# A change to a kernel

A Trainium2 kernel in Tile. Each change is traced through the code before it is run; then its result is given, and at the end why.

## The reference

~~~python
import jax, jax.numpy as jnp
from jax import lax
import numpy as np
D_MODEL = 1024
BATCH = 1
SEQ = 1024
DEPTH = 1
CHUNK = 64
Q_BLOCK = 128
MLA_HEADS = 8
QK_NOPE_DIM = 64
QK_ROPE_DIM = 32
V_HEAD_DIM = 64
Q_LORA_RANK = 384
KV_LORA_RANK = 256
MLA_WIDTH = MLA_HEADS * V_HEAD_DIM
ROPE_THETA = 10000.0
POOL_WINDOWS = (2, 4, 8, 16)
POOL_GROUPS = len(POOL_WINDOWS)
POOL_WIDTH = D_MODEL // 2
POOL_GROUP_DIM = POOL_WIDTH // POOL_GROUPS
N_BRANCHES = 2
EPS = 1e-6
IN_SIZES = (Q_LORA_RANK, KV_LORA_RANK, QK_ROPE_DIM, MLA_WIDTH, POOL_WIDTH, POOL_WIDTH, N_BRANCHES * D_MODEL)
IN_SPLITS = tuple(int(s) for s in np.cumsum(IN_SIZES)[:-1])
IN_TOTAL = int(sum(IN_SIZES))
kernel_name = "hybrid_mla_pool_gated_block"
def rms_norm(x, g):
    xf = x.astype(jnp.float32)
    y = xf * lax.rsqrt(jnp.mean(xf * xf, axis=-1, keepdims=True) + EPS)
    return (y * g.astype(jnp.float32)).astype(x.dtype)
def rope_tables(seq):
    half = QK_ROPE_DIM // 2
    inv_freq = ROPE_THETA ** (-jnp.arange(half, dtype=jnp.float32) / half)
    ang = jnp.arange(seq, dtype=jnp.float32)[:, None] * inv_freq[None, :]
    return jnp.cos(ang), jnp.sin(ang)
def apply_rope(x, cos, sin):
    xf = x.astype(jnp.float32)
    x1, x2 = jnp.split(xf, 2, axis=-1)
    out = jnp.concatenate([x1 * cos - x2 * sin, x1 * sin + x2 * cos], axis=-1)
    return out.astype(x.dtype)
def mla_attention(zq, zkv, zkr, q_norm, w_uq, kv_norm, w_ukv):
    b, s, _ = zq.shape
    cos, sin = rope_tables(s)
    c_q = rms_norm(zq, q_norm)
    q = jnp.einsum('bsr,rhd->bshd', c_q, w_uq)
    q_nope = q[..., :QK_NOPE_DIM]
    q_rope = apply_rope(q[..., QK_NOPE_DIM:], cos[None, :, None, :], sin[None, :, None, :])
    c_kv = rms_norm(zkv, kv_norm)
    kv = jnp.einsum('bsr,rhd->bshd', c_kv, w_ukv)
    k_nope = kv[..., :QK_NOPE_DIM]
    v = kv[..., QK_NOPE_DIM:]
    k_rope = apply_rope(zkr, cos[None], sin[None])
    scale = (QK_NOPE_DIM + QK_ROPE_DIM) ** -0.5
    key_chunk = jnp.arange(s) // CHUNK
    n_blocks = s // Q_BLOCK
    def one_block(i):
        start = i * Q_BLOCK
        qn = lax.dynamic_slice_in_dim(q_nope, start, Q_BLOCK, axis=1)
        qr = lax.dynamic_slice_in_dim(q_rope, start, Q_BLOCK, axis=1)
        sc = (jnp.einsum('bqhd,bkhd->bhqk', qn, k_nope).astype(jnp.float32)
              + jnp.einsum('bqhr,bkr->bhqk', qr, k_rope).astype(jnp.float32)) * scale
        q_chunk = (start + jnp.arange(Q_BLOCK)) // CHUNK
        mask = key_chunk[None, :] <= q_chunk[:, None]
        sc = jnp.where(mask[None, None], sc, -jnp.inf)
        p = jax.nn.softmax(sc, axis=-1).astype(v.dtype)
        return jnp.einsum('bhqk,bkhd->bqhd', p, v)
    o = lax.map(one_block, jnp.arange(n_blocks))
    o = jnp.transpose(o, (1, 0, 2, 3, 4)).reshape(b, s, MLA_WIDTH)
    return o
def multiscale_pool(u, pool_w, pool_scale):
    b, s, _ = u.shape
    uf = u.astype(jnp.float32)
    csum = jnp.cumsum(uf, axis=1)
    t = jnp.arange(s)
    outs = []
    for gi, w in enumerate(POOL_WINDOWS):
        sl = slice(gi * POOL_GROUP_DIM, (gi + 1) * POOL_GROUP_DIM)
        cg = csum[..., sl]
        shifted = jnp.pad(cg, ((0, 0), (w, 0), (0, 0)))[:, :s]
        count = jnp.minimum(t + 1, w).astype(jnp.float32)[None, :, None]
        d = (cg - shifted) / count - uf[..., sl]
        outs.append(jnp.einsum('bsc,cd->bsd', d, pool_w[gi].astype(jnp.float32)))
    y = jnp.concatenate(outs, axis=-1) * pool_scale.astype(jnp.float32)
    return y.astype(u.dtype)
def setup_inputs(seed: int = 0) -> dict:
    key = jax.random.key(seed)
    ks = jax.random.split(key, 14)
    f = jnp.float32
    def nrm(k, shape, fan_in):
        return jax.random.normal(k, shape, f) * (fan_in ** -0.5)
    return {
        "x": jax.random.normal(ks[0], (BATCH, SEQ, D_MODEL), f),
        "norm_in": 1.0 + 0.02 * jax.random.normal(ks[1], (D_MODEL,), f),
        "w_in": nrm(ks[2], (D_MODEL, IN_TOTAL), D_MODEL),
        "q_norm": 1.0 + 0.02 * jax.random.normal(ks[3], (Q_LORA_RANK,), f),
        "w_uq": nrm(ks[4], (Q_LORA_RANK, MLA_HEADS, QK_NOPE_DIM + QK_ROPE_DIM), Q_LORA_RANK),
        "kv_norm": 1.0 + 0.02 * jax.random.normal(ks[5], (KV_LORA_RANK,), f),
        "w_ukv": nrm(ks[6], (KV_LORA_RANK, MLA_HEADS, QK_NOPE_DIM + V_HEAD_DIM), KV_LORA_RANK),
        "pool_w": nrm(ks[7], (POOL_GROUPS, POOL_GROUP_DIM, POOL_GROUP_DIM), POOL_GROUP_DIM),
        "pool_scale": 1.0 + 0.02 * jax.random.normal(ks[8], (POOL_WIDTH,), f),
        "w_branch_attn": nrm(ks[9], (MLA_WIDTH, D_MODEL), MLA_WIDTH),
        "w_branch_pool": nrm(ks[10], (POOL_WIDTH, D_MODEL), POOL_WIDTH),
        "w_out": nrm(ks[11], (D_MODEL, D_MODEL), D_MODEL),
        "norm_final": 1.0 + 0.02 * jax.random.normal(ks[12], (D_MODEL,), f),
    }
def reference(x, norm_in, w_in, q_norm, w_uq, kv_norm, w_ukv, pool_w, pool_scale,
              w_branch_attn, w_branch_pool, w_out, norm_final):
    h = x
    for _ in range(DEPTH):
        hn = rms_norm(h, norm_in)
        z = jnp.einsum('bsd,de->bse', hn, w_in)
        zq, zkv, zkr, g_attn, u_pool, g_pool, g_merge = jnp.split(z, IN_SPLITS, axis=-1)
        y_attn = mla_attention(zq, zkv, zkr, q_norm, w_uq, kv_norm, w_ukv) * jax.nn.silu(g_attn)
        y_pool = multiscale_pool(u_pool, pool_w, pool_scale) * jax.nn.silu(g_pool)
        a = jnp.einsum('bsc,cd->bsd', y_attn, w_branch_attn)
        p = jnp.einsum('bsc,cd->bsd', y_pool, w_branch_pool)
        gate_a, gate_p = jnp.split(jax.nn.sigmoid(g_merge.astype(jnp.float32)).astype(h.dtype), 2, axis=-1)
        merged = gate_a * a + gate_p * p
        h = h + jnp.einsum('bsd,de->bse', merged, w_out)
    return rms_norm(h, norm_final)
_drawn_inputs = setup_inputs
def setup_inputs(seed=0):
    import zlib
    import numpy as np
    out = dict(_drawn_inputs(seed))
    spreads = {}
    factors = {'norm_in': 6.459, 'q_norm': 8.0, 'kv_norm': 8.0, 'pool_scale': 8.0, 'norm_final': 2.891}
    for name, (base, spread) in spreads.items():
        noise = np.random.default_rng([zlib.crc32(name.encode()), seed]).standard_normal(out[name].shape)
        drawn = base * np.exp(spread * noise) if base else spread * noise
        out[name] = __import__('jax').numpy.asarray(drawn.astype(out[name].dtype))
    for name, factor in factors.items():
        out[name] = (out[name] * factor).astype(out[name].dtype)
    return out
~~~

## The kernel

This version passes the check below. Parts that the changes do not touch are left out, as marked.

~~~python
from contextlib import ExitStack
import concourse.bass as bass
import concourse.tile as tile
from concourse import mybir
from concourse._compat import with_exitstack
from concourse.masks import make_identity
F32 = mybir.dt.float32
F32R = mybir.dt.float32r
AF = mybir.ActivationFunctionType
ALU = mybir.AluOpType
AX = mybir.AxisListType
P = 128
T = 1024
D = 1024
EPS = 1e-6
HEADS = 8
QK_DIM = 96
Q_RANK = 384
KV_RANK = 256
N_BG = 4
WARM = 8
SLOTS = {"t": 45, "wr": 1, "wh": 2, "wl": 2, "go": 2, "oa": 2, "s": 2, "p": 2, "o": 1, "f": 1}
PSUM = "spof"
class Buf:
    def __init__(self, make, tag):
        self.make, self.tag, self.real = make, tag, None
        self.writes, self.reads = [], []
        self.users = 0
        self.placed = None
    def get(self):
        if self.real is None:
            self.real = self.make()
        return self.real
class View:
    def __init__(self, buf, p0, p1, c0, c1, conv=()):
        self.buf, self.box, self.conv = buf, (p0, p1, c0, c1), conv
    def __getitem__(self, key):
        p0, p1, c0, c1 = self.box
        ps, cs = key
        a, b, _ = ps.indices(p1 - p0)
        c, d, _ = cs.indices(c1 - c0)
        return View(self.buf, p0 + a, p0 + b, c0 + c, c0 + d, self.conv)
# ... lines 43 to 45 left out
    def via(self, f):
        return View(self.buf, *self.box, self.conv + (f,))
    def f32(self):
        return self.via(lambda a: a.bitcast(F32))
# ... lines 50 to 55 left out
def real(x):
    return x.ap() if isinstance(x, View) else x
# ... lines 58 to 61 left out
class Plan:
    def __init__(self):
        self.ops = []
        self.bufs = {}
    def add(self, eng, emit, cost, reads, writes, nbytes=0):
        op = Op()
        op.eng, op.emit, op.cost, op.bytes = eng, emit, cost, nbytes
# ... lines 69 to 94 left out
    def order(self):
# ... lines 96 to 105 left out
        ready = {e: [] for e in engines}
        at = {e: 0.0 for e in engines}
# ... lines 108 to 115 left out
        while len(done) < total:
            best = None
            for e in engines:
# ... lines 119 to 132 left out
                if able:
                    first = min(a[0] for a in able)
# ... lines 135 to 171 left out
def hybrid_block_kernel(
# ... lines 173 to 182 left out
    w_p: bass.AP,
    w_ba: bass.AP,
    w_bp: bass.AP,
# ... lines 186 to 192 left out
):
# ... lines 194 to 197 left out
    pp = ctx.enter_context(tc.tile_pool(name="pp", bufs=1, space=bass.MemoryType.PSUM))
    plan = Plan()
    uid = [0]
    def buf(tag, cols, dt, name):
        uid[0] += 1
# ... lines 203 to 208 stand in the diff
        return View(b, 0, P, 0, cols)
    def dram(rows, name):
        b = Buf(lambda: tc.dram_tile([rows, T], F32, name=name), None)
        return View(b, 0, rows, 0, T)
    def t32(name):
        return buf("t", T, F32, name)
    def tr(name):
        return buf("t", T, F32R, name)
    def psum(v):
# ... lines 218 to 228 stand in the diff
            for o, a in seq:
                nc.tensor.transpose(real(o), real(a), real(ident))
        plan.add("PE", emit, 109.0 * len(seq), [m[1] for m in seq] + [ident], [m[0] for m in seq])
    def act(o, x, func, scale=1.0, bias=None, acc=None):
        def emit():
            kw = {} if bias is None else {"bias": real(bias)}
            if acc is not None:
                kw["accum_out"] = real(acc)
            nc.scalar.activation(real(o), real(x), func, scale=real(scale), **kw)
        c = 0.8333 * x.n + (52 if psum(x) else 94)
        c += 93 * len(views(scale, bias, acc))
        plan.add("ACT", emit, c, views(x, scale, bias), views(o, acc))
    def acopy(o, x):
        plan.add(
            "ACT",
            lambda: nc.scalar.copy(real(o), real(x)),
            0.8333 * x.n + (52 if psum(x) else 94),
            [x],
            [o],
# ... lines 248 to 254 stand in the diff
        if eng == "POOL":
            c = 1.0 * a.n + 90
        elif psum(a):
            c = 1.0417 * a.n + 68 + 62 * len(views(s1, s2))
        else:
            c = 0.521 * a.n + 68 + 62 * len(views(s1, s2))
        def emit():
            if op1 is None:
                e.tensor_scalar(real(o), real(a), real(s1), None, op0)
            else:
                e.tensor_scalar(real(o), real(a), real(s1), real(s2), op0, op1)
        plan.add(eng, emit, c, views(a, s1, s2), [o])
    def stt(o, a, s, b, op0, op1):
        c = 1.0417 * a.n + 68 + 62 * len(views(s))
        plan.add(
            "DVE",
            lambda: nc.vector.scalar_tensor_tensor(real(o), real(a), real(s), real(b), op0, op1),
            c,
            views(a, s, b),
            [o],
        )
# ... lines 276 to 278 left out
        plan.add("DVE", lambda: nc.vector.tensor_copy(real(o), real(a)), 0.521 * a.n + 68, [a], [o])
# ... lines 280 to 294 left out
    def dma(o, x):
        v = o if isinstance(o, View) else x
        p0, p1, c0, c1 = v.box
        plan.add(
            "SP",
            lambda: nc.sync.dma_start(real(o), real(x)),
            450,
            views(x),
            views(o),
            (p1 - p0) * (c1 - c0) * 4,
        )
    def split(h, l, x, eng="DVE"):
        acopy(h, x)
        tt(l, x, h.f32(), ALU.subtract, eng)
    def split_tile(x):
        h, l = tr("hi"), tr("lo")
        split(h, l, x)
        return h, l
    class Acc:
        def __init__(self, kind):
            if kind == "s":
                t = buf("s", T, F32, "ps")
                self.halves = [t[:, :512], t[:, 512:]]
                self.spans = [(t, 0, T)]
            else:
                self.halves = [buf(c, 512, F32, "pb") for c in kind]
                self.spans = [(t, 512 * i, 512 * i + 512) for i, t in enumerate(self.halves)]
    KINDS = ["s", "s", "pp", "of"]
    kind_at = [0]
    def next_acc():
# ... lines 325 to 337 stand in the diff
    memset(ones, 1.0)
    warm = const(1, F32, "warm")
    act(warm, ones, AF.Square)
    vec = const(17, F32, "vec")
    dma(vec, vecs)
    gin = [vec[:, k : k + 1] for k in range(8)]
    gq = [vec[:, 8 + k : 9 + k] for k in range(3)]
    gkv = [vec[:, 11 + k : 12 + k] for k in range(2)]
    pscale = [vec[:, 13 + k : 14 + k] for k in range(4)]
    plan.add("POOL", lambda: make_identity(nc, real(ident)), 500, [], [ident])
    icount = const(16, F32, "icount")
    eps = const(1, F32, "eps")
    memset(eps, EPS)
    zero = buf("wl", 1024, F32R, "zero")[:, :512]
    plan.add("DVE", lambda: nc.vector.memset(real(zero.f32()), 0.0), 300, [], [zero])
    small = const(256, F32, "small")
    small_at = [0]
    def cell(n=1):
        a = small_at[0]
        small_at[0] += n
        return small[:, a : a + n]
    ring = {}
    def cell_of(tag, n, i):
        if (tag, i % n) not in ring:
            ring[tag, i % n] = cell()
        return ring[tag, i % n]
    kr_d = [dram(32, f"kr_d{i}") for i in range(2)]
# ... lines 365 to 371 stand in the diff
            self.src, self.width, self.run, self.kt = src, width, run, kt
            self.tag = raw_tag[0]
        def load(self):
            if self.src is None:
                return
            self.raw = buf(self.tag, 1024, F32, "wr")
            n = self.kt * self.width
            o = self.raw[:, :n]
            if self.kt > 1:
                o = o.via(lambda a: a.rearrange("p (k c) -> p k c", k=self.kt))
            dma(o, self.src)
        def split(self):
            if self.src is None:
                return
            n = self.kt * self.width
            h = buf("wh", 1024, F32R, "wh")[:, :n]
            l = buf("wl", 1024, F32R, "wl")[:, :n]
            split(h, l, self.raw[:, :n])
            w = self.width
            self.h = [h[:, k * w : k * w + w] for k in range(self.kt)]
            self.l = [l[:, k * w : k * w + w] for k in range(self.kt)]
    class KrItem(Item):
        def split(self):
            t = buf("wh", 1024, F32R, "wh")[:, :512]
            k3 = lambda a: a.rearrange("p (k c) -> p k c", k=8)
            r = self.raw[:, :256].via(k3)
            hi = t.via(lambda a: k3(a)[:, :, 0:32])
            lo = t.via(lambda a: k3(a)[:, :, 32:64])
            acopy(hi, r)
            plan.ops[-1].cost = 310
            tt(lo, r, hi.f32(), ALU.subtract)
            plan.ops[-1].cost = 335
            self.h = [t[:, 64 * k : 64 * k + 64] for k in range(8)]
    items = []
    at = [0]
    def add(src, width, kt, run):
        items.append(Item(src, width, kt, run))
    def step(n=1):
        for _ in range(n):
            i = at[0]
            at[0] += 1
            if i + 1 < len(items):
                items[i + 1].split()
            if i + 2 < len(items):
                items[i + 2].load()
            items[i].run(items[i])
    xs = []
    sums = {}
    def add_square(key, sq):
        if key in sums:
            tt(sums[key], sums[key], sq, ALU.add, "POOL")
        else:
            sums[key] = sq
    pre = buf("f", 512, F32, "pre")
    for _ in range(WARM):
        mms([(pre, zero[:, :P], zero, True, True)])
        plan.ops[-1].cost = 427
    zq_acc = [Acc("s"), Acc("s"), Acc("pp")]
    def start_loads(k):
        w = t32("wq")
        x = t32("x")
        for a in range(0, T, 512 if k == 0 else T):
            b = a + (512 if k == 0 else T)
            dma(x[:, a:b], xT[k][:, a:b])
            if a == 0:
                dma(w[:, :Q_RANK], w_q[k])
        return w, x
    raws = [start_loads(k) for k in range(3)]
# ... lines 440 to 474 stand in the diff
        dma(xt, xr[128 * i : 128 * i + 128, :])
        act(xt, xt, AF.Square, acc=v_tok[:, i : i + 1])
    for j in range(16):
        memset(icount[:, j : j + 1], 1.0 / (j + 1))
    cos, sin = t32("cos"), t32("sin")
    state = {}
    def evac_latent(acc, g, key):
        z, sq = t32("z"), t32("zsq")
        for ps, a, b in acc.spans:
            act(sq[:, a:b], ps, AF.Square)
            ts(z[:, a:b], ps, g, None, ALU.mult)
        add_square(key, sq)
        return z
    def col_sum(key):
        acc = next_acc()
        sq = sums.pop(key)
        mms([(acc.halves[0][:, c : c + 1], sq[:, 128 * c : 128 * c + 128], ones, True, True) for c in range(8)])
        plan.ops[-1].cost = 16 * 107
        return acc.halves[0][:, 0:8]
# ... lines 494 to 497 left out
        acc = next_acc()
# ... lines 499 to 517 left out
        for ps, a, b in facc.spans:
            tt(z[:, a:b], z[:, a:b], ps, ALU.mult)
        return split_tile(z)
    def run_zkv(j):
        def run(it):
            acc = Acc("of") if j == 0 else next_acc()
            if j == 0:
                for c in range(3):
                    zq.append(evac_latent(zq_acc[c], gq[c], "q"))
            prod(acc, it.h, it.l, xs)
            zkv.append(evac_latent(acc, gkv[j], "kv"))
            if j == 0:
                ts(v_tok, v_tok, 1.0 / D, EPS, ALU.mult, ALU.add)
                inv_sqrt(r_tok, v_tok)
            else:
                a = spread(r_tok)
                r = t32("rstd")
                for ps, c, d in a.spans:
                    acopy(r[:, c:d], ps)
                state["r"] = r
                norm_tok("q", QK_DIM / Q_RANK, QK_DIM * EPS)
        return run
    def run_kr(it):
        acc = next_acc()
# ... lines 542 to 548 stand in the diff
            )
        f = spread(f_tok["q"])
        norm_tok("kv", 1.0 / KV_RANK, EPS)
        state["cq"] = [latent(z, f) for z in zq]
        k1, k2 = t32("kr1"), t32("kr2")
        k1, k2 = k1[0:32, :], k2[0:32, :]
        for ps, a, b in acc.spans:
            acopy(k1[:, a:b], ps[32:64, :])
            tt(k1[:, a:b], ps[0:32, :], k1[:, a:b], ALU.add)
        tt(k1, k1, state["r"][0:32, :], ALU.mult)
        shuffle(k2, k1)
        tt(k1, k1, cos[0:32, :], ALU.mult, "POOL")
        tt(k2, k2, sin[0:32, :], ALU.mult)
        tt(k1, k1, k2, ALU.add)
        kh, kl = tr("krh"), tr("krl")
        split(kh[0:32, :], kl[0:32, :], k1)
        dma(kr_d[0], kh[0:32, :].f32())
        dma(kr_d[1], kl[0:32, :].f32())
    gates = []
    def scaled(acc):
        t = t32("g")
        for ps, a, b in acc.spans:
            tt(t[:, a:b], ps, state["r"][:, a:b], ALU.mult)
        return t
    def silu(t):
        s = t32("sig")
        act(s, t, AF.Sigmoid)
        tt(t, t, s, ALU.mult, "POOL")
        return t
    def run_gattn(j):
        def run(it):
            acc = next_acc()
            prod(acc, it.h, it.l, xs)
            if j == 0:
                f = spread(f_tok["kv"])
                state["ckv"] = [latent(z, f) for z in zkv]
            gates.append(silu(scaled(acc)))
        return run
    heads = []
    shared = {}
    def make_slots():
        heads.append({n: tr(n) for n in ("qh", "ql", "kh", "kl")})
    def dress_slots(d):
# ... lines 592 to 597 left out
        dma(d["kh"][64:96, :].f32(), kr_d[0])
        dma(d["kl"][64:96, :].f32(), kr_d[1])
    def load_rope(h):
        d = heads[h % 2]
        j = 32 * (h % 4)
        for x, n in enumerate("hl"):
            dma(d["q" + n][64:96, :].f32(), qr_d[h // 4][x][j : j + 32, :])
    def load_head(h):
# ... lines 606 to 608 left out
        for x, n in enumerate("hl"):
            dma(d["q" + n][0:64, :].f32(), qn_d[p][x][r : r + 64, :])
            dma(d["k" + n][0:64, :].f32(), kn_d[p][x][r : r + 64, :])
    def run_up(p, which, first):
        def run(it):
            acc = next_acc()
            cs = state["cq"] if which == "q" else state["ckv"]
            n = len(cs)
            if first:
# ... lines 618 to 624 stand in the diff
            dst = qn_d if which == "q" else kn_d
            if p == 0:
                if which == "q":
                    make_slots()
                dma(heads[0][which + "h"][0:64, :].f32(), h[0:64, :].f32())
                dma(heads[0][which + "l"][0:64, :].f32(), l[0:64, :].f32())
            r = 64 if p == 0 else 0
            dma(dst[p][0][r:P, :], h[r:P, :].f32())
            dma(dst[p][1][r:P, :], l[r:P, :].f32())
        return run
    def run_rope(t):
        def run(it):
            acc = next_acc()
# ... lines 638 to 644 stand in the diff
            shuffle(b, a)
            tt(a, a, cos, ALU.mult, "POOL")
            tt(b, b, sin, ALU.mult)
            tt(a, a, b, ALU.add)
            h, l = split_tile(a)
            dma(qr_d[t][0], h.f32())
            dma(qr_d[t][1], l.f32())
        return run
    vt = []
    def run_v(j):
        def run(it):
            if j == 0:
                shared["v"] = (it.h, it.l)
            wh, wl = shared["v"]
            c = "pofp"[j % 4]
            ps = buf(c, 512, F32, "pv")
            sl = slice(128 * j, 128 * j + 128)
            seq = []
            for k, (ch, cl) in enumerate(state["ckv"]):
                seq += [(ch[:, sl], wh[k]), (ch[:, sl], wl[k]), (cl[:, sl], wh[k])]
            mms([(ps, a, b, n == 0, n == 5) for n, (a, b) in enumerate(seq)])
            v = tr("v")
            v4 = lambda x: v.via(
                lambda a: a.rearrange("p (h x d) -> p h x d", h=HEADS, x=2)[:, :, x, :]
            )
            pv = ps.via(lambda a: a.rearrange("p (h d) -> p h d", h=HEADS))
            acopy(v4(0), pv)
            tt(v4(1), pv, v4(0).f32(), ALU.subtract)
            vt.append(v)
# ... lines 674 to 676 left out
    items.append(KrItem(w_kr, 32, 8, run_kr))
    for j in range(2):
        add(w_z[2 + j], 128, 8, run_gattn(j))
# ... lines 680 to 689 left out
    for j in range(2, 4):
        add(w_z[2 + j], 128, 8, run_gattn(j))
    n_pre = len(items)
    def run_gate(t):
        def run(it):
            for h in range(2):
                c = slice(512 * h, 512 * h + 512)
                ps = buf("f", 512, F32, "pf")
# ... lines 698 to 706 stand in the diff
                tt(g, ps, state["r"][:, c], ALU.mult)
                dma(gate_d[t][:, c], g)
        return run
# ... lines 710 to 722 stand in the diff
            prod(acc, it.h, it.l, xs)
# ... lines 724 to 739 stand in the diff
            while sh < w:
                nxt = t32("win")
                tt(nxt[:, sh:], cur[:, sh:], cur[:, : T - sh], ALU.add, "POOL")
                vcopy(nxt[:, :sh], cur[:, :sh])
# ... lines 744 to 796 stand in the diff
    raw_tag[0] = "t"
    for t in range(8):
        add(w_ba[t], 128, 4, run_branch_a(t))
# ... lines 800 to 817 stand in the diff
    items[0].split()
    items[1].load()
    step(n_pre)
    dress_slots(heads[0])
# ... lines 822 to 824 left out
    big = [t32("pr") for _ in range(5)]
    pr_of = {7: (0, 0), 6: (1, 0), 0: (1, 896), 5: (2, 0), 1: (2, 768), 4: (3, 0), 2: (3, 640), 3: (4, 0)}
    count = [0]
    for h in range(HEADS):
# ... lines 829 to 831 left out
        for qr in range(4):
            prs = []
            for i in (2 * qr, 2 * qr + 1):
                nk = 128 * (i + 1)
                ps = buf("s", T, F32, "sc")
                q = slice(128 * i, 128 * i + 128)
# ... lines 838 to 858 left out
            for g in range(qr + 1):
                ps = buf("p", 512, F32, "pt")
                seq, parts = [], []
# ... lines 862 to 870 left out
                pt = tr("pT")
                split(pt[:, :n], pt[:, 512 : 512 + n], ps[:, :n])
                mms(
# ... lines 874 to 885 left out
            a = buf("oa", 256, F32, "oa")
            r, c = (0, 64) if h % 2 == 0 else (64, 0)
            acopy(a[r : r + 64, :], o[c : c + 64, :256])
            tt(a[r : r + 64, :], o[r : r + 64, :256], a[r : r + 64, :], ALU.add)
            y = gates[h // 2][r : r + 64, 256 * qr : 256 * qr + 256]
# ... lines 891 to 897 stand in the diff
        sl = slice(128 * i, 128 * i + 128)
        res = t32("res")
        dma(res, xr[sl, :])
        last = i == 7
        cuts = [0, 512, 768, T] if last else [0, 512, T]
        tags = "pps" if last else "pp" if i % 2 else "of"
        ss, st = cell(3), cell()
        junk = t32("junk")
        spans = list(zip(cuts, cuts[1:]))
        for n, (a, b) in enumerate(spans):
            c = slice(a, b)
            ps = buf(tags[n], T if tags[n] == "s" else 512, F32, "po")[:, : b - a]
            for k in range(8):
                mh, ml = merged[k]
                wh, wl = wo[k]
                mms(
                    [
                        (ps, mh[:, sl], wh[:, c], k == 0, False),
                        (ps, mh[:, sl], wl[:, c], False, False),
                        (ps, ml[:, sl], wh[:, c], False, k == 7),
# ... lines 918 to 1003 left out
~~~

## The check

Each version is built for the chip and then run in the instruction-level simulator with its race detector on. The run must end, and the outputs must be finite and agree with the reference within bounds. A version can fail by a data race, a semaphore race, a deadlock, NaN or inf, wrong values, a read of memory that it has not written, or a refusal by the build. The simulator fills memory that was never written with NaN and refuses most reads of bytes that still belong to an earlier tile. Tile gives a tile its slot at its first write; tiles of one tag take their slots in the order in which the code first writes them, while other ready work may be reordered; a deadlock over slots is found when the kernel is built.

## Change 1, to the kernel above

~~~diff
--- before.py
+++ after.py
@@ -203,6 +203,7 @@
         nm = f"{name}_{uid[0]}"
         pool = pp if tag in PSUM else tp
         b = Buf(lambda: pool.tile([P, cols], dt, tag=tag, bufs=SLOTS[tag], name=nm), tag)
+        b.nm = name
         return View(b, 0, P, 0, cols)
     def const(cols, dt, name):
         b = Buf(lambda: cp.tile([P, cols], dt, name=name), None)
@@ -218,11 +219,12 @@
         return isinstance(v, View) and v.buf.tag is not None and v.buf.tag in PSUM
     def views(*xs):
         return [x for x in xs if isinstance(x, View)]
-    def mms(seq):
+    def mms(seq, onto=False):
         def emit():
+            kw = {"skip_group_check": True} if onto else {}
             for o, a, b, s, e in seq:
-                nc.tensor.matmul(real(o), real(a), real(b), start=s, stop=e)
-        cost = sum(max(107.0, 2.5 + b.n / 2.4) for _, _, b, _, _ in seq)
+                nc.tensor.matmul(real(o), real(a), real(b), start=s, stop=e, **kw)
+        cost = sum(max(60.0, 13.0 + b.n / 2.4) for _, _, b, _, _ in seq)
         plan.add("PE", emit, cost, [x for m in seq for x in m[1:3]], [m[0] for m in seq])
     def transposes(seq):
         def emit():
@@ -248,7 +250,7 @@
         )
     def tt(o, a, b, op, eng="DVE"):
         e = nc.vector if eng == "DVE" else nc.gpsimd
-        c = 1.0417 * a.n + 68 if eng == "DVE" else 2.105 * a.n + 150
+        c = 1.2 * a.n + 70 if eng == "DVE" else 2.7 * a.n + 150
         plan.add(eng, lambda: e.tensor_tensor(real(o), real(a), real(b), op), c, [a, b], [o])
     def ts(o, a, s1, s2, op0, op1=None, eng="DVE"):
         e = nc.vector if eng == "DVE" else nc.gpsimd
@@ -325,13 +327,15 @@
         k = KINDS[kind_at[0] % 4]
         kind_at[0] += 1
         return Acc(k)
-    def prod(acc, wh, wl, xs):
-        n = len(xs)
-        for k, (xh, xl) in enumerate(xs):
+    def halves(hl):
+        return [tuple((v[:, :512], v[:, 512:]) for v in pair) for pair in hl]
+    def prod(acc, wh, wl, mov):
+        n = len(mov)
+        for k, (xh, xl) in enumerate(mov):
             seq = []
             for a, b, f, l in ((wh, xh, k == 0, False), (wh, xl, False, False), (wl, xh, False, k == n - 1)):
                 for h in range(2):
-                    seq.append((acc.halves[h], a[k], b[:, 512 * h : 512 * h + 512], f, l))
+                    seq.append((acc.halves[h], a[k], b[h], f, l))
             mms(seq)
     ident = const(P, F32, "ident")
     ones = const(1, F32, "ones")
@@ -365,7 +369,11 @@
     qr_d = [[dram(P, f"qr_d{t}{i}") for i in range(2)] for t in range(2)]
     qn_d = [[dram(P, f"qn_d{p}{i}") for i in range(2)] for p in range(4)]
     kn_d = [[dram(P, f"kn_d{p}{i}") for i in range(2)] for p in range(4)]
-    gate_d = [dram(P, f"gate_d{t}") for t in range(N_BG)]
+    gate_d = [dram(P, f"gate_d{t}") for t in range(16)]
+    gp_d = [dram(P, f"gp_d{t}") for t in range(4)]
+    d_d = [dram(P, f"d_d{t}") for t in range(4)]
+    y_d = [dram(P, f"y_d{t}") for t in range(4)]
+    ma_d = [dram(P, f"ma_d{t}") for t in range(8)]
     raw_tag = ["wr"]
     class Item:
         def __init__(self, src, width, kt, run):
@@ -440,35 +448,30 @@
     for k in range(8):
         w, x = raws[k]
         wh, wl = buf("wh", 1024, F32R, "wqh"), buf("wl", 1024, F32R, "wql")
-        h, l = tr("xh"), tr("xl")
-        step_n = 512 if k == 0 else T
+        xa, xb = tr("xa"), tr("xb")
+        if k < 4:
+            xs.append(((xa[:, :512], xb[:, :512]), (xa[:, 512:], xb[:, 512:])))
+            step_n = 512
+        else:
+            xs.append(((xa[:, :512], xa[:, 512:]), (xb[:, :512], xb[:, 512:])))
+            step_n = T
         for a in range(0, T, step_n):
             c = slice(a, a + step_n)
-            act(h[:, c], x[:, c], AF.Copy, scale=gin[k])
+            h, l = (xs[k][0][a // 512], xs[k][1][a // 512]) if k < 4 else (xa, xb)
+            act(h, x[:, c], AF.Copy, scale=gin[k])
             if a == 0:
                 if k == 0:
                     vcopy(wh[:, :Q_RANK], w[:, :Q_RANK])
                     tt(wl[:, :Q_RANK], w[:, :Q_RANK], wh[:, :Q_RANK].f32(), ALU.subtract)
                 else:
                     split(wh[:, :Q_RANK], wl[:, :Q_RANK], w[:, :Q_RANK])
-            stt(l[:, c], x[:, c], gin[k], h[:, c].f32(), ALU.mult, ALU.subtract)
-        xs.append((h, l))
+            stt(l, x[:, c], gin[k], h.f32(), ALU.mult, ALU.subtract)
         if k + 3 < 8:
             raws.append(start_loads(k + 3))
+        h, l = xs[k]
         for a, b, f, e in ((wh, h, k == 0, False), (wh, l, False, False), (wl, h, False, k == 7)):
             for hf in range(2):
-                mms(
-                    [
-                        (
-                            zq_acc[c].halves[hf],
-                            a[:, 128 * c : 128 * c + 128],
-                            b[:, 512 * hf : 512 * hf + 512],
-                            f,
-                            e,
-                        )
-                        for c in range(3)
-                    ]
-                )
+                mms([(zq_acc[c].halves[hf], a[:, 128 * c : 128 * c + 128], b[hf], f, e) for c in range(3)])
     v_tok, r_tok = cell(8), cell(8)
     for i in range(8):
         xt = t32("xt")
@@ -542,7 +545,7 @@
         for k, (xh, xl) in enumerate(xs):
             mms(
                 [
-                    (acc.halves[h][:64, :], it.h[k], b[:, 512 * h : 512 * h + 512], k == 0 and j == 0, k == 7 and j == 1)
+                    (acc.halves[h][:64, :], it.h[k], b[h], k == 0 and j == 0, k == 7 and j == 1)
                     for j, b in enumerate((xh, xl))
                     for h in range(2)
                 ]
@@ -618,7 +621,7 @@
                 shared[which] = (it.h, it.l)
             wh, wl = shared[which]
             o = n * (p if which == "k" else p % 2)
-            prod(acc, wh[o : o + n], wl[o : o + n], cs)
+            prod(acc, wh[o : o + n], wl[o : o + n], halves(cs))
             h, l = tr("uh"), tr("ul")
             for ps, a, b in acc.spans:
                 split(h[:, a:b], l[:, a:b], ps)
@@ -638,7 +641,7 @@
             if t == 0:
                 shared["r"] = (it.h, it.l)
             wh, wl = shared["r"]
-            prod(acc, wh[3 * t : 3 * t + 3], wl[3 * t : 3 * t + 3], state["cq"])
+            prod(acc, wh[3 * t : 3 * t + 3], wl[3 * t : 3 * t + 3], halves(state["cq"]))
             a, b = t32("ra"), t32("rb")
             for ps, c, d in acc.spans:
                 acopy(a[:, c:d], ps)
@@ -698,9 +701,9 @@
                 for k, (xh, xl) in enumerate(xs):
                     mms(
                         [
-                            (ps, it.h[k], xh[:, c], k == 0, False),
-                            (ps, it.h[k], xl[:, c], False, False),
-                            (ps, it.l[k], xh[:, c], False, k == 7),
+                            (ps, it.h[k], xh[h], k == 0, False),
+                            (ps, it.h[k], xl[h], False, False),
+                            (ps, it.l[k], xh[h], False, k == 7),
                         ]
                     )
                 g = buf("go", 512, F32, "go")
@@ -710,13 +713,145 @@
     for t in range(N_BG):
         add(w_z[14 + t], 128, 8, run_gate(t))
     ys = []
-    ds = [None] * 4
-    gpool = [None] * 4
     yp = [None] * 4
-    m_a = [None] * 8
     merged = [None] * 8
     wo = [None] * 8
     gl = {}
+    B = {
+        "b11": [(xs[k][0][0], xs[k][1][0]) for k in range(4)],
+        "b21": [(xs[4 + k][0][0], xs[4 + k][1][0]) for k in range(4)],
+        "b22": [(xs[4 + k][0][1], xs[4 + k][1][1]) for k in range(4)],
+    }
+    lft, rgt = slice(0, 512), slice(512, T)
+    x_again = {}
+    def load_x(k):
+        a, b = t32("xa"), t32("xb")
+        dma(a, xT[k])
+        dma(b, xT[4 + k])
+        x_again[k] = (a, b)
+    def put(name, v):
+        t = tr(name)
+        h, l = t[:, :512], t[:, 512:]
+        split(h, l, v)
+        B.setdefault(name, []).append((h, l))
+    def block_sums(k):
+        a, b = x_again.pop(k)
+        tt(a[:, lft], a[:, rgt], a[:, lft], ALU.subtract)
+        ts(a[:, lft], a[:, lft], gin[k], None, ALU.mult)
+        act(a[:, rgt], a[:, rgt], AF.Copy, scale=gin[k])
+        put("t1", a[:, lft])
+        stt(a[:, rgt], b[:, rgt], gin[4 + k], a[:, rgt], ALU.mult, ALU.subtract)
+        stt(b[:, rgt], b[:, rgt], gin[4 + k], a[:, lft], ALU.mult, ALU.subtract)
+        put("t2", b[:, rgt])
+        put("t3", a[:, rgt])
+        stt(b[:, lft], b[:, lft], gin[4 + k], b[:, rgt], ALU.mult, ALU.subtract)
+        put("t4", b[:, lft])
+    class Pair(Item):
+        ORDER = (("A11", "b11"), ("S1", "t1"), ("S2", "t2"), ("A12", "b21"), ("S3", "t3"), ("S4", "b22"), ("A22", "t4"))
+        def __init__(self, i, posts, eng, beside=()):
+            self.i, self.posts, self.eng, self.beside = i, posts, eng, dict(beside)
+            self.src = w_z[i]
+        def load(self):
+            self.q = {}
+            for e in range(2):
+                raw = t32("wr")
+                dma(raw.via(lambda a: a.rearrange("p (k c) -> p k c", k=8)), w_z[self.i + e])
+                self.q[f"A{e + 1}1"], self.q[f"A{e + 1}2"] = raw[:, lft], raw[:, rgt]
+        def operand(self, name):
+            j = len(self.ops)
+            t = buf(("wh", "t", "wl", "t", "wh", "t", "wl")[j], T, F32R, "wp")
+            split(t[:, lft], t[:, rgt], self.q[name])
+            self.ops[name] = [(t[:, 128 * k : 128 * k + 128], t[:, 512 + 128 * k : 640 + 128 * k]) for k in range(4)]
+        def both(self, name, a, b, op, home):
+            o = self.q[home]
+            tt(o, self.q[a], self.q[b], op)
+            self.q[name] = o
+        def preps(self):
+            self.ops = {}
+            S, A = ALU.subtract, ALU.add
+            return [
+                lambda: (self.operand("A11"), self.operand("A22")),
+                lambda: (self.both("S1", "A21", "A22", A, "A22"), self.operand("S1")),
+                lambda: self.both("S3", "A11", "A21", S, "A21"),
+                lambda: (self.both("S2", "S1", "A11", S, "A11"), self.operand("S2")),
+                lambda: self.operand("A12"),
+                lambda: self.operand("S3"),
+                lambda: (self.both("S4", "A12", "S2", S, "A12"), self.operand("S4")),
+            ]
+        def product(self, bank, which, first):
+            if which + 2 in self.beside:
+                self.beside[which + 2].load()
+            if which + 1 in self.beside:
+                self.beside[which + 1].split()
+            if which in self.beside:
+                self.beside[which].go(self)
+            a, b = self.ORDER[which]
+            for k, ((ah, al), (bh, bl)) in enumerate(zip(self.ops[a], B[b])):
+                mms(
+                    [
+                        (bank, ah, bh, first and k == 0, False),
+                        (bank, ah, bl, False, False),
+                        (bank, al, bh, False, k == 3),
+                    ],
+                    onto=not first,
+                )
+        def run(self, it, tick):
+            s = buf("s", T, F32, "ps")
+            a, c = s[:, lft], s[:, rgt]
+            r = state["r"]
+            o1, o2 = t32("z"), t32("z")
+            c11, c12, c21, c22 = o1[:, lft], o1[:, rgt], o2[:, lft], o2[:, rgt]
+            self.product(a, 0, True)
+            acopy(c21, a)
+            tick()
+            self.product(c, 1, True)
+            tt(c22, c, c21, ALU.add)
+            tick()
+            b = buf("p", 512, F32, "pb")
+            self.product(b, 2, True)
+            tt(c12, b, c21, ALU.add)
+            tick()
+            self.product(a, 3, False)
+            tt(c11, a, r[:, lft], ALU.mult)
+            tick()
+            self.product(b, 4, False)
+            tt(c22, b, c22, ALU.add)
+            tt(c22, c22, r[:, rgt], ALU.mult, self.eng)
+            tick()
+            self.product(c, 5, False)
+            tt(c12, c, c12, ALU.add)
+            tt(c12, c12, r[:, rgt], ALU.mult, self.eng)
+            self.posts[0](o1)
+            tick()
+            self.product(b, 6, False)
+            tt(c21, b, c21, ALU.add)
+            tt(c21, c21, r[:, lft], ALU.mult, self.eng)
+            self.posts[1](o2)
+            tick()
+    loaded, ready = [0], [0]
+    def step_on(n):
+        for _ in range(n):
+            i = at[0]
+            at[0] += 1
+            it = items[i]
+            pair = isinstance(it, Pair)
+            while loaded[0] < min(i + 3, len(items)):
+                items[loaded[0]].load()
+                loaded[0] += 1
+            todo = []
+            while ready[0] < min(i + 2, len(items)):
+                nxt = items[ready[0]]
+                ready[0] += 1
+                todo += nxt.preps() if isinstance(nxt, Pair) else [nxt.split]
+            tick = lambda: todo and todo.pop(0)()
+            if pair:
+                it.run(it, tick)
+                while todo:
+                    tick()
+            else:
+                while todo:
+                    tick()
+                it.run(it)
     def run_direct(t):
         def run(it):
             acc = next_acc()
@@ -724,16 +859,34 @@
             gl[t] = scaled(acc)
             act(gl[t], gl[t], AF.Sigmoid)
         return run
-    def run_u(g):
+    def run_branch_a(t):
         def run(it):
+            if t < N_BG:
+                gl[t] = t32("gate")
+                dma(gl[t], gate_d[t])
+                act(gl[t], gl[t], AF.Sigmoid)
             acc = next_acc()
-            prod(acc, it.h, it.l, xs)
-            if g == 0:
-                raw, h, l = t32("pw"), tr("pwh"), tr("pwl")
-                dma(raw[:, :512].via(lambda a: a.rearrange("p (k c) -> p k c", k=4)), w_p)
-                split(h[:, :512], l[:, :512], raw[:, :512])
-                shared["pw"] = (h, l)
-            u = scaled(acc)
+            prod(acc, it.h, it.l, halves(ys))
+            g = gl.pop(t)
+            for ps, a, b in acc.spans:
+                tt(g[:, a:b], ps, g[:, a:b], ALU.mult)
+            dma(ma_d[t], g)
+            if t % 2 == 0:
+                load_x(t // 2)
+            else:
+                block_sums(t // 2)
+        return run
+    def spill_silu(dst):
+        def f(o):
+            dma(dst, silu(o))
+        return f
+    def spill_sigmoid(dst):
+        def f(o):
+            act(o, o, AF.Sigmoid)
+            dma(dst, o)
+        return f
+    def windows(g):
+        def f(u):
             w = 2 << g
             cur = u
             sh = 1
@@ -744,53 +897,59 @@
                 cur = nxt
                 sh *= 2
             tt(cur[:, : w - 1], cur[:, : w - 1], icount[:, : w - 1], ALU.mult)
-            d = t32("d")
-            tt(d[:, : w - 1], cur[:, : w - 1], u[:, : w - 1], ALU.subtract)
-            stt(d[:, w - 1 :], cur[:, w - 1 :], 1.0 / w, u[:, w - 1 :], ALU.mult, ALU.subtract)
-            ds[g] = split_tile(d)
-        return run
-    def run_gpool(g):
-        def run(it):
-            acc = next_acc()
-            prod(acc, it.h, it.l, xs)
-            gpool[g] = silu(scaled(acc))
-        return run
-    def run_pw(g):
-        def run(it):
-            acc = next_acc()
-            ph, pl = (v[:, 128 * g : 128 * g + 128] for v in shared["pw"])
-            prod(acc, [ph], [pl], [ds[g]])
-            y = gpool[g]
+            tt(cur[:, : w - 1], cur[:, : w - 1], u[:, : w - 1], ALU.subtract)
+            stt(cur[:, w - 1 :], cur[:, w - 1 :], 1.0 / w, u[:, w - 1 :], ALU.mult, ALU.subtract)
+            dma(d_d[g], cur)
+        return f
+    class PoolItem(Item):
+        def __init__(self, g):
+            super().__init__(w_p if g == 0 else None, 128, 4, self.go)
+            self.g = g
+        def load(self):
+            super().load()
+            self.d, self.y = t32("d"), t32("gp")
+            dma(self.d, d_d[self.g])
+            dma(self.y, gp_d[self.g])
+        def split(self):
+            super().split()
+            if self.g == 0:
+                shared["pw"] = (self.h, self.l)
+            self.ds = split_tile(self.d)
+        def go(self, it):
+            g = self.g
+            acc = Acc("of")
+            ph, pl = (v[g] for v in shared["pw"])
+            prod(acc, [ph], [pl], halves([self.ds]))
             for ps, a, b in acc.spans:
-                stt(y[:, a:b], ps, pscale[g], y[:, a:b], ALU.mult, ALU.mult)
-            yp[g] = split_tile(y)
-        return run
-    def run_branch_a(t):
-        def run(it):
-            if t < N_BG:
-                gl[t] = t32("gate")
-                dma(gl[t], gate_d[t])
-                act(gl[t], gl[t], AF.Sigmoid)
-            acc = next_acc()
-            prod(acc, it.h, it.l, ys)
-            g = gl.pop(t)
-            for ps, a, b in acc.spans:
-                tt(g[:, a:b], ps, g[:, a:b], ALU.mult)
-            m_a[t] = g
-        return run
-    def run_branch_p(t):
-        def run(it):
+                stt(self.y[:, a:b], ps, pscale[g], self.y[:, a:b], ALU.mult, ALU.mult)
+            dma(y_d[g], self.y)
+    class BranchItem(Item):
+        def __init__(self, t):
+            super().__init__(w_bp[t], 128, 4, self.go)
+            self.t = t
+        def load(self):
+            super().load()
+            self.g, self.m = t32("gate"), t32("ma")
+            dma(self.g, gate_d[8 + self.t])
+            dma(self.m, ma_d[self.t])
+        def split(self):
+            super().split()
+            if self.t == 0:
+                for g in range(4):
+                    y = t32("y")
+                    dma(y, y_d[g])
+                    yp[g] = split_tile(y)
+        def go(self, it):
+            t, g = self.t, self.g
             raw = t32("wo")
             dma(raw, w_o[t])
             acc = next_acc()
-            prod(acc, it.h, it.l, yp)
+            prod(acc, it.h, it.l, halves(yp))
             wo[t] = split_tile(raw)
-            g = gl.pop(8 + t)
             for ps, a, b in acc.spans:
                 tt(g[:, a:b], ps, g[:, a:b], ALU.mult)
-            tt(g, g, m_a[t], ALU.add, "DVE" if t == 7 else "POOL")
+            tt(g, g, self.m, ALU.add, "DVE" if t == 7 else "POOL")
             merged[t] = split_tile(g)
-        return run
     direct = list(range(N_BG, 8))
     for t in direct[:2]:
         add(w_z[14 + t], 128, 8, run_direct(t))
@@ -800,18 +959,14 @@
         if t % 2 == 1 and len(direct) > 2 + t // 2:
             u = direct[2 + t // 2]
             add(w_z[14 + u], 128, 8, run_direct(u))
-    for g in range(4):
-        add(w_z[6 + g], 128, 8, run_u(g))
-    for g in range(4):
-        add(w_z[10 + g], 128, 8, run_gpool(g))
-        if g:
-            add(None, 0, 0, run_pw(g - 1))
-    for t in range(8, 16):
-        add(w_z[14 + t], 128, 8, run_direct(t))
-        if t == 8:
-            add(None, 0, 0, run_pw(3))
+    for g in (0, 2):
+        items.append(Pair(10 + g, (spill_silu(gp_d[g]), spill_silu(gp_d[g + 1])), "DVE"))
+        items.append(Pair(6 + g, (windows(g), windows(g + 1)), "DVE"))
+    pool = [PoolItem(g) for g in range(4)]
+    for t, beside in ((8, ()), (10, [(2, pool[0]), (4, pool[1])]), (12, [(2, pool[2]), (4, pool[3])]), (14, ())):
+        items.append(Pair(14 + t, (spill_sigmoid(gate_d[t]), spill_sigmoid(gate_d[t + 1])), "POOL", beside))
     for t in range(8):
-        add(w_bp[t], 128, 4, run_branch_p(t))
+        items.append(BranchItem(t))
     items[0].load()
     dma(cos, cos_t)
     dma(sin, sin_t)
@@ -891,7 +1046,8 @@
             tt(y, a[r : r + 64, :], y, ALU.mult, "POOL")
     for g in gates:
         ys.append(split_tile(g))
-    step(len(items) - n_pre)
+    loaded[0], ready[0] = n_pre + 2, n_pre + 1
+    step_on(len(items) - n_pre)
     nf = t32("nf")
     dma(nf, nfin)
     for i in range(8):
~~~

### Trace

1. Inventory, in diff order.
- `buf`: adds the label `b.nm`.
- `mms`: gains `onto`, which passes `skip_group_check`. PE and `tt` cost numbers change, affecting planning only.
- `prod`: takes pre-halved moving operands, with a new helper `halves`.
- DRAM tiles: `gate_d` grows to 16, and `gp_d`, `d_d`, `y_d`, `ma_d` are added.
- x loading: for k<4, `xa` holds high and low of tokens 0–511 and `xb` of tokens 512–1023. For k>=4, `xa` is high and `xb` is low.
- `run_kr`, `run_up`, `run_rope`, `run_gate`: index halves.
- `B`, `load_x`, `block_sums`, `Pair`, `step_on`: a seven-product block scheme over tags `wh`, `wl`, `t`, `s`, `p`.
- `PoolItem`, `BranchItem`, `windows`, spills: work routed through DRAM.
- The item list and the final step call change.

2. x layout. For k=0, a=0: `h, l = (xs[k][0][a // 512], xs[k][1][a // 512])` gives `xa[:, :512]` and `xa[:, 512:]`. At a=512 it gives the two halves of `xb`. For k=7, whole tiles are written at once, as `step_n = T`. In `prod`, `b[h]` of `xh=(xa[:, :512], xb[:, :512])` picks the high part of each token half. Both layouts hand over [128,512] views. `run_kr` and `run_gate` index the same way. The latents and `ys`, `yp`, `ds` are whole tiles and go through `halves`; `run_v` keeps slicing whole `ckv` tiles. The printed users agree.

3. Is the block algebra right? Let C_e = A_e1·B1 + A_e2·B2, with k 0–3 in the left half of the raw weights.
- `block_sums`: `a[:, lft]` becomes B12−B11 times gin (T1), and `a[:, rgt]` becomes B12. Then `a[:, rgt]` = B22−B12 (T3), reading `b[:, rgt]` while it is still raw. Next, `b[:, rgt]` = B22−T1 (T2), and `b[:, lft]` = B21−T2 (t4).
- Weights: S1=A21+A22, S3=A11−A21, S2=S1−A11, S4=A12−S2.
- C11: bank a = A11B11 + A12B21. Correct.
- C22: (S2T2+S3T3) + (S1T1+A11B11). This expands to A21B12+A22B22.
- C12: (S1T1+S4B22) + (S2T2+A11B11) = A11B12+A12B22.
- C21: S2T2+S3T3+A22(B21−T2) + A11B11 = A21B11+A22B21. The sign of t4 is reversed and it is added, so it closes.

4. In-place homes. S1 overwrites A22 after `operand("A22")` in the first prep. S3 overwrites A21 after S1 used it. S2 overwrites A11 after its operand and S3. S4 overwrites A12 after `operand("A12")`. No value is lost. Outputs: `c21` holds A11B11 until the last product, and `c22` and `c12` read it earlier. Row factors: left blocks use `r[:, lft]` and right ones `r[:, rgt]`.

5. PSUM accumulation. `s` has 1024 fp32, so `a` and `c` are whole separate banks, and `b` is a third. The first product on each has start at k=0; later ones have `first=False`, so no start at all. By the Trainium skill's page on PSUM, the written bits stay set until the next start in that bank, reads do not change them, and the hardware allows a synchronised mid-group read. No other group starts in these banks while the tiles live, and `PoolItem` takes `Acc("of")`. So the second group adds. The reads between (`acopy(c21, a)`, `tt(c22, c, c21, ...)`) conflict with the later writes of the same bank and are tracked accesses.

6. Engine legality. POOL gets only SBUF operands: `tt(c22, c22, r[:, rgt], ALU.mult, self.eng)`. Each DVE instruction has at most one PSUM input. The fp32r operands made in `operand` and `put` are written by `split` into F32R tiles. Bank outputs are 512 wide.

7. DRAM names. `gp_d[g]` comes from Pair 10+g and `d_d[g]` from Pair 6+g, both before Pair 24 loads pool[0]. `gate_d[8]` comes from Pair 22, and Branch0 loads it at the start of Pair 26. `gate_d[15]` comes from Pair 28, and Branch7 loads at Branch5. `ma_d` is written in branch A. `y_d[3]` is written in Pair 26 at product 4 and read in Branch0's split during Pair 28. Every read has an earlier writer.

8. Counters. `step(n_pre)` ends having split item n_pre and loaded n_pre+1, so `loaded = n_pre+2` and `ready = n_pre+1` match. `step_on` loads i+2 before splitting i+1, while early items share one `wr` slot. Can it lock? The second raw waits for the first raw's split, which needs only its own raw and a `wh`/`wl` slot. The plan emits operations by readiness, and nothing in that split depends on the second load. No cycle.

9. `wh` and `wl`, two slots each. Ops order A11, A22, S1, S2, A12, S3, S4 takes wh, t, wl, t, wh, t, wl. Ordinary pair: after product 0 the live `wh` are the current A12 and next A11; next A12 comes after product 3. `wl` likewise.
With `shared["pw"]` in Pair 24: pool[0].split at product 1 asks for a third `wh` beside current A12 and next A11. It waits for product 3, which needs neither pw nor `pool[0].go`. That matmul sits later in code but on different banks, so it may go ahead.
Then next A12 waits for next product 0, and Pair 28's A11 for Pair 26's product 3. Pair 28's A12 follows pool[3].go. `wl`: pw low waits for product 1, and next S1 for product 5. Each wait points at work that does not depend on the waiter. It relies on the planner's reordering, whose slot lines are left out.

10. `t`, 45 slots.
- At the last branch A item: 12 x, r, 8 ys, gl, 2 reloads, 12 block tiles, 4 raws, 3 operands = 43. Its product then frees 8 ys before the four new block tiles need more.
- Pair phase base: 4+8+16+1 = 29. Pair 24 at product 2: 3 operands, 2 outputs, 4 raws, next A22, pw raw, pool[0] y and ds (3), pool[1] d and y (2) = 45, with S2's tile released by product 2. pool[1]'s ds then waits for releases from product 3 and pool[0].go, neither needing a `t`.
- Pair 28: 29+3+2+3+1 = 38, and eight yp would give 46, but b11's four tiles end with product 0, leaving 42 plus a transient y.
- Branch7: 14+14+8+2+1+2 = 41.
Tight, but no closed cycle appears.

11. Windows. The first `nxt` makes `cur` differ from `u` even for w=2, so in-place writes to `cur` do not spoil `u`; the in-place inputs overlap exactly. Head divisor `icount` and tail `1.0 / w` match the reference.

12. Precision. The sums are fp32, then split high/low into three products. The extra cancellation is a small factor over fp32-level error, unlikely to break bounds.

13. Weighing. No data, naming or legality fault was found. The riskiest access is the accumulation onto an already read bank, closed by `first and k == 0`, which leaves the written bits set. The remaining risk is slot deadlock around `pw` in `wh`, because the hidden planner lines decide it. The forecast is that the version passes.

Verdict before the run: it passes the check (chance of passing: 77 in 100).

### Result

The version passed the check.

## Why change 1 passed

A near version produced NaN or inf:

~~~text
NonfiniteError: y_d3_5033 has 131072 nan elements, 100%
~~~

From that version to this one (the hunks that bear on the fault; 10 others are left out):

~~~diff
--- before.py
+++ after.py
@@ -924,8 +930,4 @@
         def load(self):
             super().load()
-            if self.t == 0:
-                for g in range(4):
-                    yp[g] = t32("y")
-                    dma(yp[g], y_d[g])
             self.g, self.m = t32("gate"), t32("ma")
             dma(self.g, gate_d[8 + self.t])
@@ -935,5 +937,7 @@
             if self.t == 0:
                 for g in range(4):
-                    yp[g] = split_tile(yp[g])
+                    y = t32("y")
+                    dma(y, y_d[g])
+                    yp[g] = split_tile(y)
         def go(self, it):
             t, g = self.t, self.g
@@ -957,12 +961,9 @@
             add(w_z[14 + u], 128, 8, run_direct(u))
     for g in (0, 2):
-        items.append(Pair(10 + g, (spill_silu(gp_d[g]), spill_silu(gp_d[g + 1])), "POOL"))
-    for g in (0, 2):
+        items.append(Pair(10 + g, (spill_silu(gp_d[g]), spill_silu(gp_d[g + 1])), "DVE"))
         items.append(Pair(6 + g, (windows(g), windows(g + 1)), "DVE"))
-    for t in (8, 10, 12, 14):
-        items.append(Pair(14 + t, (spill_sigmoid(gate_d[t]), spill_sigmoid(gate_d[t + 1])), "POOL"))
-        if t in (10, 12):
-            for g in (t - 10, t - 9):
-                items.append(PoolItem(g))
+    pool = [PoolItem(g) for g in range(4)]
+    for t, beside in ((8, ()), (10, [(2, pool[0]), (4, pool[1])]), (12, [(2, pool[2]), (4, pool[3])]), (14, ())):
+        items.append(Pair(14 + t, (spill_sigmoid(gate_d[t]), spill_sigmoid(gate_d[t + 1])), "POOL", beside))
     for t in range(8):
         items.append(BranchItem(t))
~~~

The easiest place to break was the trip of `y_d` through DRAM. Code order decides it, because a read placed before the write has no writer to depend on. `step_on` loads item i+2 before it runs item i. At Pair 26 it therefore calls Branch0's `load` before `self.beside[which].go(self)` has run `pool[2]` and `pool[3]`, which write `y_d[2]` and `y_d[3]`. The passing version reads in `split` instead: `dma(y, y_d[g])` runs in the tick after product 0 of Pair 28, after both writes.

The near version had `dma(yp[g], y_d[g])` in Branch0's `load`. Its removed list lines give the order Pair 26, PoolItem 2, PoolItem 3, Pair 28, Branch0. Branch0 was thus loaded at the start of PoolItem 3's turn, before `dma(y_d[g], self.y)` for g = 3. The other three were already written. That fits the message: only `y_d3_5033` is named, and 131072 = 128 × 1024 elements, 100%, is an entire never-written tile, which the simulator fills with NaN.

With `beside`, a read left in `load` would come before the writes of both `y_d[2]` and `y_d[3]` (not run). The banks add rightly because only `first and k == 0` starts a group, as the Trainium skill's page on PSUM describes. A simulator pass does not settle the chip.

The trace in hindsight. The forecast was right. Step 7 decided it: "written in Pair 26 at product 4 and read in Branch0's split during Pair 28" is the order the near version lacked. Step 13 ranks the bank accumulation as riskiest, though the near run broke on the `y_d` order.

Step 10 has one false count: "29+3+2+3+1 = 38". Before its split Branch0 holds raw, gate and ma, and Branch1, loaded at Pair 28, holds three more: 29+3+2+6 = 40. After the split, with eight `yp`, one transient `y` and b11's four gone, it is 39+8+1−4 = 44, still within 45. Step 10 also has `pool[1]`'s `ds` wait on a release from product 3, which frees no `t` tile: its operand A12 lies in `wh`. The room comes from S2's tile after product 2, the pw raw after its split, and `pool[0]`'s `ds` and `y` after `pool[0].go`.

Steps 8 and 9 rested on the left-out planner lines; the pass settles that the build finds no slot deadlock. Step 12 was a guess; the pass settles it for these inputs.

To carry over. When a value is moved through DRAM and items are loaded ahead of their turn, place each read in code order against the last write, using the real lookahead: here `load` runs two items early and `split` one.
